# A change to a kernel

A Trainium2 kernel in raw Bass. Each change is traced through the code before it is run; then its result is given, and at the end why.

## The inputs

From the reference program:

~~~python
D_MODEL = 1024
BATCH = 1
SEQ = 2048
DEPTH = 1
DEC_BATCH = 8
DEC_SEQ = 1
PAST_LEN = 4096
PAGE_SIZE = 128
GLA_HEADS = 4
GLA_DV = D_MODEL // 2 // GLA_HEADS
GLA_DK = GLA_DV // 2
GLA_WIDTH = GLA_HEADS * GLA_DV
GLA_KWIDTH = GLA_HEADS * GLA_DK
GLA_RANK = 16
GLA_TAU = 16.0
GLA_CHUNK = 64
SWA_HEADS = 8
SWA_HD = 64
SWA_KV_HEADS = 2
SWA_GROUP = SWA_HEADS // SWA_KV_HEADS
SWA_WIDTH = SWA_HEADS * SWA_HD
SWA_KVWIDTH = SWA_KV_HEADS * SWA_HD
WINDOW = 128
MIX_WIDTH = GLA_WIDTH + SWA_WIDTH
EPS = 1e-6
NEG_INF = -1e30
SPLITS = (GLA_KWIDTH, GLA_KWIDTH, GLA_WIDTH, GLA_WIDTH, GLA_RANK,
          SWA_WIDTH, SWA_KVWIDTH, SWA_KVWIDTH, SWA_WIDTH)
IN_WIDTH = sum(SPLITS)
SPLIT_POINTS = [int(o) for o in np.cumsum(SPLITS)[:-1]]
kernel_name = "hymba_gla_swa_sink_step"
_drawn_inputs = setup_inputs
def setup_inputs(seed: int = 0) -> dict:
    key = jax.random.key(seed)
    ks = jax.random.split(key, 16)
    w_buf = min(WINDOW, PAST_LEN)
    f32 = jnp.float32
    return {
        "x_prompt": jax.random.normal(ks[0], (BATCH, SEQ, D_MODEL), f32),
        "x_sample": jax.random.normal(ks[1], (DEC_BATCH, DEC_SEQ, D_MODEL), f32),
        "state_gla": 0.5 * jax.random.normal(ks[2], (DEPTH, DEC_BATCH, GLA_HEADS, GLA_DK, GLA_DV), f32),
        "cache_win_k": jax.random.normal(ks[3], (DEPTH, DEC_BATCH, w_buf, SWA_KV_HEADS, SWA_HD), f32),
        "cache_win_v": jax.random.normal(ks[4], (DEPTH, DEC_BATCH, w_buf, SWA_KV_HEADS, SWA_HD), f32),
        "norm_in": 1.0 + 0.01 * jax.random.normal(ks[5], (DEPTH, D_MODEL), f32),
        "w_in": jax.random.normal(ks[6], (DEPTH, D_MODEL, IN_WIDTH), f32) * D_MODEL ** -0.5,
        "w_gate_up": jax.random.normal(ks[7], (DEPTH, GLA_RANK, GLA_KWIDTH), f32) * GLA_RANK ** -0.5,
        "b_gate": 0.1 * jax.random.normal(ks[8], (DEPTH, GLA_KWIDTH), f32),
        "gla_norm": 1.0 + 0.01 * jax.random.normal(ks[9], (DEPTH, GLA_DV), f32),
        "attn_sinks": 0.5 * jax.random.normal(ks[10], (DEPTH, SWA_HEADS), f32),
        "w_out": jax.random.normal(ks[11], (DEPTH, MIX_WIDTH, D_MODEL), f32) * MIX_WIDTH ** -0.5,
        "norm_f": 1.0 + 0.01 * jax.random.normal(ks[12], (D_MODEL,), f32),
    }
def setup_inputs(seed=0):
    import zlib
    import numpy as np
    out = dict(_drawn_inputs(seed))
    spreads = {}
    factors = {'norm_in': 3.645, 'gla_norm': 40.334, 'attn_sinks': 64.0, 'norm_f': 33.31}
    for name, (base, spread) in spreads.items():
        noise = np.random.default_rng([zlib.crc32(name.encode()), seed]).standard_normal(out[name].shape)
        drawn = base * np.exp(spread * noise) if base else spread * noise
        out[name] = __import__('jax').numpy.asarray(drawn.astype(out[name].dtype))
    for name, factor in factors.items():
        out[name] = (out[name] * factor).astype(out[name].dtype)
    return out
~~~

## The kernel

This version passes the check below. Parts that the changes do not touch are left out, as marked.

~~~python
from contextlib import ExitStack
import concourse.bass as bass
from concourse import mybir
F32 = mybir.dt.float32
F16 = mybir.dt.float16
BF16 = mybir.dt.bfloat16
I32 = mybir.dt.int32
ALU = mybir.AluOpType
ACT = mybir.ActivationFunctionType
AX = mybir.AxisListType
P = 128
D = 1024
# ... lines 13 to 19 left out
FT = HG * DK // P
KVH, GRP, HD = 2, 4, 64
# ... lines 22 to 42 left out
class Tile:
    def __init__(self, off, j=None):
        self.off, self.j = off, j
# ... lines 46 to 52 left out
    def static(self):
        return self.j is None
    @property
    def tokens(self):
        return NS if self.static and self.off == NT else P
    @property
    def sample(self):
        return self.static and self.off == NT
class Events:
    def __init__(self, sem, names):
        self.sem, self.names = sem, names
    def at(self, name, t):
        return t.n * len(self.names) + (self.names.index(name) + 1)
    def wait(self, eng, name, t):
        if not (t.static and t.off < 0):
            eng.wait_ge(self.sem, self.at(name, t))
class Ring:
    def __init__(self, banks, full, freed, order, tail=None, head=None):
        self.banks, self.full, self.freed, self.order = banks, full, freed, order
        self.tail = order if tail is None else tail
        self.head = [(u, n) for n in range(2) for u, _ in order] if head is None else head
# ... lines 74 to 77 left out
    def _in_head(self, t):
        return t.static and t.off < 2
    def bank(self, name, t):
        if self._in_head(t):
            return self.banks[self.head.index((name, t.off)) % 2]
        return self.banks[(len(self.order) * t.p + self._index(name, t)) % 2]
    def wait_full(self, eng, name, t):
        if self._in_head(t):
            eng.wait_ge(self.full, self.head.index((name, t.off)) + 1)
        else:
            eng.wait_ge(self.full, t.n * len(self.order) + (self._index(name, t) + 1))
    def wait_freed(self, eng, name, t):
        who = dict(self._list(t))[name]
        if self._in_head(t):
            before = self.head[:self.head.index((name, t.off)) + 1]
            eng.wait_ge(self.freed[who], sum(1 for u, _ in before if dict(self.order)[u] == who))
            return
        total = sum(1 for _, w in self.order if w == who)
        rank = [u for u, w in self._list(t) if w == who].index(name) + 1
        eng.wait_ge(self.freed[who], t.n * total + rank)
    def wait_free(self, eng, name, t):
        if self._in_head(t):
            i = self.head.index((name, t.off))
            if i >= 2:
                before, n = self.head[i - 2]
# ... lines 103 to 109 left out
def bcast(ap, axis, n):
    ap = ap.unsqueeze(axis)
    shape = list(ap.shape)
    shape[axis] = n
    return ap.broadcast_to(shape)
def hymba_step_kernel(nc, xT_d, xq_d, xsT_d, xs_d, w_d, gin_d, gout_d, wgu_d, bg_d, sink_d, normf_d, normfT_d,
                      state_d, kcT_d, vc_d, sinks_s_d, ident_d, tri_d, lvl_d, leafscan_d, band_d,
                      y_d, ys_d, Sp_d, kp_d, vp_d, Ss_d, ksT_d, vs_d):
    with ExitStack() as ctx:
        def sb(name, shape, dt=F32):
            return ctx.enter_context(nc.sbuf_tensor(name, shape, dt))
        def sem(name):
            return ctx.enter_context(nc.semaphore(name))
# ... lines 123 to 141 left out
        flex = sb("flex", [P, 8192])
        stage = [flex[:, 4096 * s:4096 * s + 4096] for s in range(2)]
        stage += [w[:, :, :].rearrange("p d c -> p (d c)").bitcast(F32) for w in (wo_hi, wo_lo)]
        at = [0]
        def part(n):
            at[0] += n
            return flex[:, at[0] - n:at[0]]
        xres = part(D)
        QE = part(4 * FT * P).rearrange("p (l f h c) -> p l f h c", l=4, f=FT, h=2)
        gates = part(D)
        PT = part(2 * 2 * P).rearrange("p (h k c) -> p h k c", h=2, k=2)
        KST = part(HG * DK)
        at[0] = 4096
        EX = part(8 * FT * P).rearrange("p (s f c) -> p s f c", s=8, f=FT)
        PR = part(2 * 2 * 2 * P).rearrange("p (s h c) -> p s h c", s=2, h=2)
        QL = part(FT * P).rearrange("p (f c) -> p f c", f=FT)
        AT = part(HG * P).rearrange("p (h c) -> p h c", h=HG)
        bsum = part(FT * P).rearrange("p (f c) -> p f c", f=FT)
        assert at[0] <= 8192
        lsum = sb("decay_sum_leaf", [P, FT, P])
        ogT_hi = sb("ogT_hi", [P, DT, P], F16)
        ogT_lo = sb("ogT_lo", [P, DT, P], F16)
# ... lines 164 to 170 stand in the diff
        leafscan = sb("leaf_scan", [P, 2, P])
        diag = sb("rstd_diag", [P, P])
        gin = sb("norm_in", [P, DT])
        gout = sb("gla_norm", [P, DT])
        wgu = sb("w_gate_up", [RANK, HG * DK])
        bg = sb("b_gate", [P, FT])
        sink = sb("sinks", [P, 8])
        nsink = sb("neg_sinks", [P, 8])
        wabs = sb("w_abs", [P, 2, DT])
        wcol = sb("w_col", [P, 4])
        gs = sb("w_scale", [P, 2, DT])
        inv = sb("inv_scale", [P, NG])
        invq = sb("inv_scale_q", [P, 2])
        ones = sb("ones", [P, 1])
        xst = sb("x_stat", [P, 2, 8])
        ost = sb("o_stat", [P, 8, HG])
        hst = sb("h_stat", [P, 8])
        wst = sb("win_stat", [P, 6, 8])
        amax = sb("row_max", [P, 4])
        isc = sb("row_unscale", [P, 2])
# ... lines 191 to 199 left out
        tail_out = sem("tail_out")
        w_row = sem("w_rowmax_done")
        w_max = sem("w_max_done")
        w_scaled = sem("w_scale_done")
        w_dve = sem("w_dve_steps")
        w_hi_done = sem("w_hi_done")
        w_lo_done = sem("w_lo_done")
        w_lo_pool = sem("w_lo_pool")
        w_in_place = sem("w_scaled_in_place")
        w_hi_pool = sem("w_hi_for_pool")
        first_in = sem("first_in")
        ones_set = sem("ones_set")
        init = sem("init_done")
        pj = Ring(banks[0:2], sem("proj_full"), {"act": sem("proj_freed_act"), "dve": sem("proj_freed_dve")},
                  [("bc", "dve"), ("gqk", "act"), ("sq", "act"), ("sklow", "dve"), ("gv", "dve"),
                   ("gg", "act"), ("sg", "act")],
                  [("bc", "dve"), ("gqk", "act"), ("sq", "act"), ("sklow", "dve"), ("gv", "dve"), ("low", "act"),
                   ("gates", "act"), ("z", "dve"), ("kt", "dve"), ("kv0", "dve"), ("kv1", "dve"), ("sc0", "dve"),
                   ("sc1", "dve"), ("kv2", "dve"), ("kv3", "dve"), ("pT", "dve"), ("pv", "dve"), ("o", "dve"),
                   ("ss", "dve"), ("y", "dve"), ("hs", "dve")],
# ... lines 220 to 226 stand in the diff
                  [("glT", "act"), ("z", "dve"), ("pt0", "dve"), ("pt1", "act"), ("pt2", "act"), ("pt3", "act"),
                   ("KST", "act"), ("SU", "dve"), ("og0", "dve"), ("og1", "dve")])
        act_u = Events(sem("act_norm"), ["ssq", "ln", "exp", "hi"])
        dve_u = Events(sem("dve_norm"), ["ms", "n0", "n1", "rstd", "diag", "lo"])
        act_g = Events(sem("act_gla"), ["az", "ez", "l1", "E"])
        dve_g = Events(sem("dve_gla"), ["mz", "la", "lc", "scan", "Q", "QF", "L16"])
# ... lines 233 to 240 stand in the diff
                                        "gsc1", "isc", "hms", "hn0", "hn1", "hr", "y"])
        act_o = Events(sem("act_out"), ["oss", "oln", "oexp", "hi0", "hi1", "hss", "hln", "hexp"])
        kT_in = sem("sample_keys_in")
        v_in = sem("sample_values_in")
        state_in = sem("sample_state_in")
        sx_in = sem("sample_x_in")
        smp = {"act": Events(sem("sample_act"), ["az", "ez", "l1", "a", "exp", "oln", "oexp", "hln", "hexp"]),
               "dve": Events(sem("sample_dve"), [
                   "mz", "km", "qz", "q2", "la", "kT", "qsz", "qs", "mx0", "mx", "nm", "esi", "sum", "den", "rden",
                   "pn", "sq", "n0", "n1", "rstd", "on", "gg", "am", "amc", "rsc", "rscs", "og", "hi", "lo",
                   "isc", "h0", "h1", "hsq", "hsum", "hn0", "hn1", "hr", "hn", "out"]),
               "pool": Events(sem("sample_pool"), ["am"])}
        w_at = [0]
        def wpart(n):
            w_at[0] += n
            return w_region[:, w_at[0] - n:w_at[0]]
        s_state = wpart(NS * FT * DV).rearrange("p (b f c) -> p b f c", b=NS, f=FT)
        s_kT = wpart(NS * P).rearrange("p (b c) -> p b c", b=NS)
        s_v = wpart(NS * P).rearrange("p (b c) -> p b c", b=NS)
        s_km = wpart(NS * HG * DK).rearrange("p (b c) -> p b c", b=NS)[0:NS]
# ... lines 261 to 284 left out
        def head(u, i):
            return (u // 2 * 2 + i) * KVH + u % 2
# ... lines 287 to 306 left out
        def _(sp):
            def load_x(t):
                n = t.tokens
                if not (t.static and t.off < 1):
# ... lines 311 to 316 left out
                if not (t.static and t.off < 1):
# ... lines 318 to 335 left out
            for dst, src in ((gout[:, :], gout_d), (wgu[:, :], wgu_d), (bg[:, :], bg_d), (sink[:, :], sink_d), (normf[:, :], normf_d),
                             (leafmask[:, :], tri_d), (lvlmask[:, :, :], lvl_d), (leafscan[:, :, :], leafscan_d),
                             (band[:, :, :], band_d), (s_sink[:, 0:1], sinks_s_d),
# ... lines 339 to 345 left out
            def body(t):
                n = t.tokens
                if not (t.static and t.off == 0):
                    sp.wait_ge(y_out, t.n * 16)
                sp.dma_start(xres, xq_d[bass.ds(t.n, 1)].rearrange("a p c -> (a p) c")).then_inc(xres_in, 16)
                if not (t.static and t.off + 2 > NT):
# ... lines 352 to 386 left out
        def _(pe):
# ... lines 388 to 413 left out
            def proj(t, name):
                if t.static and t.off <= 1:
# ... lines 416 to 419 left out
                dve_u.wait(pe, "lo", t)
                bank = pj.bank(name, t)
                if name == "gqk":
                    mm = features(t, bank, 0, COL[name], 4)
                elif name == "sq":
                    mm = features(t, bank, 0, COL[name], 4)
                elif name == "gates":
                    mm = features(t, bank, 0, COL["gg"], DT, step=NS)
                elif name == "sklow":
                    features(t, bank, 0, COL[name], 1)
                    mm = rows(t, bank, P, COL[name] + P, P + RANK)
                else:
                    mm = rows(t, bank, 0, COL[name], 512)
                mm.then_inc(pj.full, 1)
            def scores(t, pair):
                units = [f"s{2 * pair + h}" for h in range(KVH)]
                for name in units:
                    at_ring.wait_free(pe, name, t)
                if pair == 0:
                    pj.wait_freed(pe, "sq", t)
# ... lines 440 to 461 stand in the diff
                        c = (2 * i + kb) * P
                        tp = nc.tensor.transpose(bank[:, c:c + P], PR[:, u % 2, i, kb * P:kb * P + P], ident[:, :])
                tp.then_inc(tr.full, 1)
            def values(t, u):
                if u == 0 and not (t.static and t.off == 0):
                    dve_o.wait(pe, "sg", t + -1)
                tr.wait_freed(pe, f"pt{u}", t)
                h = u % 2
                for i in range(2):
                    c = (u // 2 * 2 + i) * P + h * HD
                    for kb in range(2):
                        mm = nc.tensor.matmul(accS[:, c:c + HD], PT[:, i, kb, :],
                                              vwin[:, t.p, kb, h * HD:h * HD + HD], start=kb == 0, stop=kb == 1)
                mm.then_inc(pe_pv.sem, 1)
            def turn_low(t):
                tr.wait_free(pe, "glT", t)
                pj.wait_freed(pe, "sklow", t)
                nc.tensor.transpose(tr.bank("glT", t)[0:RANK, 0:P], glow[:, t.p, :], ident[:, :]).then_inc(tr.full, 1)
            def gate_up(t):
                tr.wait_free(pe, "z", t)
# ... lines 482 to 487 left out
            def leaf_scores(t):
                for h in range(2):
                    at_ring.wait_free(pe, f"leaf{h}", t)
                dve_g.wait(pe, "QF", t)
                for f in range(FT):
                    for h in range(2):
                        r = h * DK
                        mm = nc.tensor.matmul(at_ring.bank(f"leaf{h}", t)[:, f * P:f * P + P],
                                              EX[r:r + DK, S_LEAFK, f, :], QL[r:r + DK, f, :], start=True, stop=True)
                        if f == FT - 1:
                            mm.then_inc(at_ring.full, 1)
            def level_scores(t, name, l0):
                at_ring.wait_free(pe, name, t)
                bank = at_ring.bank(name, t)
                for l in range(2):
                    for f in range(FT):
                        c = (l * FT + f) * P
                        mm = nc.tensor.matmul(bank[:, c:c + P], EX[:, l0 + l, f, :],
                                              QE[:, l0 + l, f].rearrange("p h c -> p (h c)"), start=True, stop=True)
                mm.then_inc(at_ring.full, 1)
            def turn_keys(t):
                tr.wait_free(pe, "KST", t)
                dve_g.wait(pe, "QF", t)
                for f in range(FT):
                    tp = nc.tensor.transpose(tr.bank("KST", t)[:, f * P:f * P + P], EX[:, S_STATE, f, :], ident[:, :])
                tp.then_inc(tr.full, 1)
            def gla_out(t):
                if not (t.static and t.off == 0):
                    dve_o.wait(pe, "gg", t + -1)
                    tr.wait_freed(pe, "SU", t + -1)
                at_ring.wait_freed(pe, "L2", t)
                pj.wait_freed(pe, "gv", t)
                for f in range(FT):
                    nc.tensor.matmul(accG[:, f * 2 * DV:(f + 1) * 2 * DV], EX[:, S_INTER, f, :],
                                     S_bd[:, f].rearrange("p h c -> p (h c)"), start=f == 0, stop=False,
                                     skip_group_check=True)
                for h in range(HG):
                    mm = nc.tensor.matmul(accG[:, h * DV:h * DV + DV], AT[:, h, :],
                                          gv[:, t.p, h * DV:h * DV + DV], start=False, stop=h == HG - 1,
                                          skip_group_check=True)
# ... lines 528 to 537 left out
            def turn_out(t, g):
# ... lines 539 to 543 left out
                for k in range(4):
                    c = (4 * g + k) * P
                    tp = nc.tensor.transpose(bank[:, k * P:k * P + n], gates[0:n, c:c + P], ident[0:n, 0:n])
                tp.then_inc(tr.full, 1)
            def out_proj(t, g):
                n = t.tokens
                name = f"y{g}"
                at_ring.wait_free(pe, name, t)
                if g == 0:
                    tr.wait_freed(pe, "og1", t)
                    if t.static and t.off == 0:
# ... lines 555 to 557 left out
                split_product(at_ring.bank(name, t)[0:n, :],
                              [(ogT_hi[:, f, 0:n], ogT_lo[:, f, 0:n], wo_hi[:, f, c:c + 512], wo_lo[:, f, c:c + 512])
                               for f in range(DT)]).then_inc(at_ring.full, 1)
# ... lines 561 to 564 left out
            def s_turn_low():
                bank = s_begin("low")
                pj.wait_freed(pe, "sklow", S)
                nc.tensor.transpose(bank[0:RANK, 0:NS], glow[0:NS, S.p, :], ident[0:NS, 0:NS]).then_inc(pj.full, 1)
# ... lines 569 to 575 left out
            def s_turn_keys():
                bank = s_begin("kt")
                for f in range(FT):
                    tp = nc.tensor.transpose(bank[0:NS, f * P:f * P + P], gk[:, S.p, f, 0:NS], ident[:, :])
# ... lines 580 to 596 left out
            def s_turn_probs():
                bank = s_begin("pT")
                after(pe, "dve_pn")
                for b in range(NS):
                    tp = nc.tensor.transpose(bank[:, 8 * b:8 * b + 8], s_p[:, b, :], ident[0:8, 0:8])
# ... lines 602 to 634 left out
            for name, n in pj.head[:-4]:
# ... lines 636 to 639 left out
            pe.wait_ge(init, 1)
            def body(t):
                nxt = t + 1
                early = t.static and t.off == 0
                turn_low(t)
                if early:
# ... lines 646 to 652 left out
                if early:
# ... lines 654 to 660 left out
                if not early:
# ... lines 662 to 671 left out
                if not early:
# ... lines 673 to 679 left out
                if not (t.static and t.off + 2 > NT):
# ... lines 681 to 728 left out
        def _(act):
# ... lines 730 to 733 left out
            def norm_rows(t):
# ... lines 735 to 738 left out
                nc.scalar.activation(s[:, 3:4], s[:, 2:3], ACT.Exp, scale=-0.5).then_inc(act_u.sem, 1)
            def split_u(t):
                n = t.tokens
                pj.wait_freed(act, "bc", t)
                if not (t.static and t.off < 2):
                    pj.wait_full(act, "sg", t + -2)
                nc.scalar.copy(u_hi[:, t.p, :, 0:n], xT[:, :, 0:n]).then_inc(act_u.sem, 1)
            def take_qk(t):
# ... lines 747 to 749 left out
                nc.scalar.activation(gq[:, t.p, :, 0:n], bank[:, 0:2, 0:n], ACT.Identity, scale=invq[:, 0:1])
                nc.scalar.activation(gk[:, t.p, :, 0:n], bank[:, 2:4, 0:n], ACT.Identity,
                                     scale=inv[:, 0:1]).then_inc(pj.freed["act"], 1)
            def take_sq(t):
# ... lines 754 to 756 left out
                nc.scalar.activation(sq[:, t.p, :, 0:n], bank[:, :, 0:n], ACT.Identity,
                                     scale=invq[:, 1:2]).then_inc(pj.freed["act"], 1)
            def take_gate(t, g):
                n, name = t.tokens, ("gg", "sg")[g]
                pj.wait_full(act, name, t)
                if g == 0 and not (t.static and t.off == 0):
                    tr.wait_full(act, "og1", t + -1)
                nc.scalar.activation(gates[0:n, g * 512:g * 512 + 512], pj.bank(name, t)[0:n, :], ACT.Silu,
                                     scale=inv[0:n, 4 + g:5 + g]).then_inc(pj.freed["act"], 1)
            def take_low(t):
                tr.wait_full(act, "glT", t)
                nc.scalar.copy(glT[:, :], tr.bank("glT", t)[0:RANK, 0:P]).then_inc(tr.freed["act"], 1)
            def log_gate(t):
                tr.wait_freed(act, "z", t)
                nc.scalar.activation(EX[:, 1], EX[:, 0], ACT.Abs).then_inc(act_g.sem, 1)
                act_g.wait(act, "az", t)
                nc.scalar.activation(EX[:, 1], EX[:, 1], ACT.Exp, scale=-1.0).then_inc(act_g.sem, 1)
                act_g.wait(act, "ez", t)
                nc.scalar.activation(EX[:, 1], EX[:, 1], ACT.Ln, bias=1.0).then_inc(act_g.sem, 1)
            def decays(t):
                dve_g.wait(act, "scan", t)
                nc.scalar.activation(EX[:, S_INTER], bsum[:, :, :], ACT.Exp, scale=1 / TAU)
                nc.scalar.activation(dec[:, :].unsqueeze(2), bsum[:, :, P - 1:P], ACT.Exp, scale=1 / TAU)
                pool_g.wait(act, "D", t)
# ... lines 781 to 799 stand in the diff
                nc.scalar.copy(PT[:, :, :, :].rearrange("p a b c -> p (a b c)"),
                               tr.bank(f"pt{f}", t)[:, :]).then_inc(tr.freed["act"], 1)
            def sink_term(t):
                dve_w.wait(act, "esi", t)
                nc.scalar.activation(wst[:, 2, :], wst[:, 2, :], ACT.Exp).then_inc(act_w.sem, 1)
            def take_kst(t):
                tr.wait_full(act, "KST", t)
                nc.scalar.copy(KST[:, :], tr.bank("KST", t)[:, 0:2 * P]).then_inc(tr.freed["act"], 1)
            def head_norm(t):
                n = t.tokens
                pe_o.wait(act, "o", t)
                for h in range(HG):
                    sq_ = nc.scalar.activation(junk[0:n, h * DV:h * DV + DV], accG[0:n, h * DV:h * DV + DV], ACT.Square,
                                               accum_out=ost[0:n, 0, h:h + 1])
                sq_.then_inc(act_o.sem, 1)
                dve_o.wait(act, "oms", t)
                nc.scalar.activation(ost[0:n, 2, :], ost[0:n, 1, :], ACT.Ln).then_inc(act_o.sem, 1)
                act_o.wait(act, "oln", t)
                nc.scalar.activation(ost[0:n, 3, :], ost[0:n, 2, :], ACT.Exp, scale=-0.5).then_inc(act_o.sem, 1)
            def take_out(t, g):
# ... lines 820 to 823 left out
            def final_norm(t):
                n = t.tokens
                at_ring.wait_freed(act, "y1", t)
# ... lines 827 to 831 left out
                nc.scalar.activation(hst[0:n, 3:4], hst[0:n, 2:3], ACT.Exp, scale=-0.5).then_inc(act_o.sem, 1)
            def split_w(g):
# ... lines 834 to 838 left out
                for d in range(DVE_TILES[g]):
                    h = nc.scalar.activation(hi[:, d], src[:, d], ACT.Identity, scale=gs[:, g % 2, d:d + 1])
                h.then_inc(w_hi_done, 1)
                for d in range(DVE_TILES[g], DT):
                    h = nc.scalar.activation(src[:, d], src[:, d], ACT.Identity, scale=gs[:, g % 2, d:d + 1])
# ... lines 844 to 849 left out
            def s_low():
                pj.wait_full(act, "low", S)
                nc.scalar.copy(glT[:, 0:NS], pj.bank("low", S)[0:RANK, 0:NS]).then_inc(pj.freed["act"], 1)
            def s_take_gates():
                pj.wait_full(act, "gates", S)
                bank = pj.bank("gates", S)[:, 0:DT * NS].rearrange("p (d b) -> p d b", d=DT)
                nc.scalar.activation(s_gates[:, 0:4], bank[:, 0:4], ACT.Silu, scale=inv[:, 4:5])
                nc.scalar.activation(s_gates[:, 4:8], bank[:, 4:8], ACT.Silu, scale=inv[:, 5:6]
                                     ).then_inc(pj.freed["act"], 1)
                nc.scalar.preload_act_table_set(LOG_EXP_SET)
            def s_log_gate():
# ... lines 861 to 863 left out
                s_step(s_z[:, 1], s_z[:, 1], ACT.Exp, scale=-1.0)
                after(act, "act_ez")
                s_step(s_z[:, 1], s_z[:, 1], ACT.Ln, bias=1.0)
            def s_decay():
                after(act, "dve_la")
                s_step(s_z[:, 4], s_z[:, 3], ACT.Exp, scale=1 / TAU)
            def s_probs():
                after(act, "dve_esi")
                pj.wait_freed(act, "sc1", S)
                nc.scalar.activation(s_p, s_p, ACT.Exp)
                s_step(s_st[:, 3, :], s_st[:, 2, :], ACT.Exp)
            def s_rsqrt(x, ln, out, ready, names):
# ... lines 876 to 878 left out
                s_step(out, ln, ACT.Exp, scale=-0.5)
            for dst, src in ((ident[:, :], ident_d), (gin[:, :], gin_d)):
# ... lines 881 to 885 left out
            for g in range(NG):
                if g == NG - 1:
# ... lines 888 to 890 left out
                    probs(Tile(0), 0)
                    probs(Tile(0), 1)
# ... lines 893 to 905 left out
            def body(t):
                nxt = t + 1
                early = t.static and t.off == 0
                if not early:
# ... lines 910 to 912 left out
                    probs(t, 0)
                    probs(t, 1)
                    take_sq(nxt)
                decays(t)
                if early:
                    act.wait_ge(w_lo_done, NG)
                    act.wait_ge(w_lo_pool, NG)
                probs(t, 2)
                take_pt(t, 1)
                probs(t, 3)
# ... lines 923 to 925 left out
                if early:
# ... lines 927 to 930 left out
                if not (t.static and t.off + 2 > NT):
# ... lines 932 to 935 left out
                if not (t.static and t.off + 2 > NT):
# ... lines 937 to 940 left out
                if not (t.static and t.off + 2 > NT):
# ... lines 942 to 948 left out
            probs(t, 0)
            probs(t, 1)
            take_sq(S)
            decays(t)
            probs(t, 2)
            take_pt(t, 1)
            probs(t, 3)
# ... lines 956 to 971 left out
        def _(dve):
            V = nc.vector
            def rsqrt_step(ev, names, a, y0, tmp, y, t, gain=1.0):
# ... lines 975 to 979 left out
                V.scalar_tensor_tensor(out=y, in0=tmp, scalar=1.5 * gain, in1=y0, op0=ALU.add,
                                       op1=ALU.mult).then_inc(ev.sem, 1)
                ev.wait(dve, names[2], t)
            def mean_square(t):
                s = xst[0:t.tokens, t.p]
                act_u.wait(dve, "ssq", t)
                V.tensor_scalar(s[:, 1:2], s[:, 0:1], 1.0 / D, EPS, ALU.mult, ALU.add).then_inc(dve_u.sem, 1)
            def norm_x(t):
# ... lines 988 to 990 left out
                if not (t.static and t.off == 0):
                    pj.wait_full(dve, "bc", t + -1)
                V.tensor_scalar(diag[0:n, 0:n], ident[0:n, 0:n], s[:, 5:6], None, ALU.mult).then_inc(dve_u.sem, 1)
            def scale_u(t):
# ... lines 995 to 997 left out
                V.tensor_tensor(xT[:, :, 0:n], xT[:, :, 0:n], bcast(pj.bank("bc", t)[:, 0:n], 1, DT),
                                ALU.mult).then_inc(pj.freed["dve"], 1)
# ... lines 1000 to 1004 left out
            def take_kv(t):
# ... lines 1006 to 1014 left out
                V.tensor_scalar(glow[0:n, t.p, :], bank[0:n, 2 * P:2 * P + RANK], inv[0:n, 2:3], None,
                                ALU.mult).then_inc(pj.freed["dve"], 1)
            def take_gv(t):
                n = t.tokens
                pj.wait_full(dve, "gv", t)
                V.tensor_scalar(gv[0:n, t.p, :], pj.bank("gv", t)[0:n, :], inv[0:n, 3:4], None,
                                ALU.mult).then_inc(pj.freed["dve"], 1)
            def take_z(t):
                tr.wait_full(dve, "z", t)
                bank = tr.bank("z", t)
                for f in range(FT):
                    z = V.tensor_scalar(EX[:, 0, f, :], bank[:, f * P:f * P + P], bg[:, f:f + 1], None, ALU.add)
                z.then_inc(tr.freed["dve"], 1)
                tr.wait_freed(dve, "z", t)
                V.tensor_scalar(EX[:, 2], EX[:, 0], 0.0, None, ALU.min).then_inc(dve_g.sem, 1)
            def sums(t):
# ... lines 1031 to 1036 left out
                for f in range(FT):
                    V.tensor_tensor_scan(bsum[:, f, :], leafscan[:, 0, :], EX[:, 2, f, :], 0.0, ALU.mult, ALU.add)
                    sc = V.tensor_tensor_scan(lsum[:, f, :], leafscan[:, 1, :], EX[:, 3, f, :], 0.0, ALU.mult, ALU.add)
                sc.then_inc(dve_g.sem, 1)
            def factors(t):
                act_g.wait(dve, "E", t)
                for l, s in enumerate(LEVELS):
                    for h in range(2):
                        r = h * DK
                        late = lambda ap: ap.rearrange("p f (b c) -> p f b c", c=2 * s)[:, :, :, s:2 * s]
                        V.tensor_tensor(QE[r:r + DK, l, :, h, :].rearrange("p f (b c) -> p f b c", c=s),
# ... lines 1048 to 1051 left out
                V.tensor_tensor(EX[:, 0:6], EX[:, 0:6], bcast(gk[:, t.p], 1, 6), ALU.mult).then_inc(dve_g.sem, 1)
            def assemble_leaves(t):
                for h in range(2):
                    at_ring.wait_full(dve, f"leaf{h}", t)
                    V.tensor_tensor(heads_of(h), at_ring.bank(f"leaf{h}", t)[:, 0:FT * P].rearrange(
                        "p (f c) -> p f c", f=FT), bcast(leafmask[:, :], 1, FT), ALU.mult
                                    ).then_inc(at_ring.freed["dve"], 1)
            def assemble_levels(t):
                at_ring.wait_freed(dve, "leaf1", t)
                at_ring.wait_full(dve, "L1", t)
                lv = at_ring.bank("L1", t)[:, :].rearrange("p (l h c) -> p l h c", l=2, h=HG)
                V.tensor_copy(AT[0:64, :, 64:128], lv[0:64, 0])
                V.tensor_copy(AT[0:32, :, 32:64], lv[0:32, 1, :, 0:32])
                V.tensor_copy(AT[64:96, :, 96:128], lv[64:96, 1, :, 32:64]).then_inc(at_ring.freed["dve"], 1)
                at_ring.wait_freed(dve, "L1", t)
                at_ring.wait_full(dve, "L2", t)
                if not (t.static and t.off == 0):
                    pe_pv.wait(dve, "pv3", t + -1)
                V.tensor_copy(kwin[:, 1 - t.p, 0:P], kwin[:, t.p, P:2 * P])
                masked_copy(t, 2).then_inc(dve_g.sem, 1)
                dve_g.wait(dve, "L16", t)
                V.tensor_copy(vwin[:, 1 - t.p, 0, :], vwin[:, t.p, 1, :]).then_inc(win_kept.sem, 1)
                masked_copy(t, 3).then_inc(at_ring.freed["dve"], 1)
            def heads_of(h):
                return AT.rearrange("p (f h) c -> p f h c", h=2)[:, :, h, :]
            def masked_copy(t, l):
                s = LEVELS[l]
                return V.copy_predicated(
                    AT.rearrange("p h (b c) -> p h b c", c=2 * s)[:, :, :, s:2 * s],
                    bcast(lvlmask[:, l, :].bitcast(I32).rearrange("p (b c) -> p b c", c=s), 1, HG),
                    at_ring.bank("L2", t)[:, (l - 2) * 256:(l - 1) * 256].rearrange(
                        "p (h b c) -> p h b c", h=HG, c=s))
            def update_state(t):
                tr.wait_full(dve, "SU", t)
                bank = tr.bank("SU", t)
                for h in range(HG):
                    r, f = DK * (h % 2), h // 2
                    s = S_bd[r:r + DK, f, h % 2, :]
# ... lines 1090 to 1104 stand in the diff
                    pe_pv.wait(dve, f"pv{f - 1}", t)
                elif not (t.static and t.off == 0):
                    pe_pv.wait(dve, "pv3", t + -1)
# ... lines 1108 to 1114 stand in the diff
                dve_w.wait(dve, "den", t)
                V.reciprocal(wst[:, 5, :], wst[:, 4, :]).then_inc(dve_w.sem, 1)
            def gate_window(t):
                n = t.tokens
                pool_w.wait(dve, "gs", t)
                pe_pv.wait(dve, "pv3", t)
                V.tensor_tensor(gates[0:n, 512:1024], gates[0:n, 512:1024], accS[0:n, :], ALU.mult
                                ).then_inc(dve_o.sem, 1)
                dve_o.wait(dve, "sg", t)
                V.tensor_reduce(amax[0:n, 0:1], gates[0:n, 512:1024], AX.X, ALU.max, apply_absolute_value=True
                                ).then_inc(dve_o.sem, 1)
            def mean_heads(t):
                o = ost[0:t.tokens]
                act_o.wait(dve, "oss", t)
                V.tensor_scalar(o[:, 1, :], o[:, 0, :], 1.0 / DV, EPS, ALU.mult, ALU.add).then_inc(dve_o.sem, 1)
            def gate_gla(t):
                n = t.tokens
                o = ost[0:n]
                act_o.wait(dve, "oexp", t)
                rsqrt_step(dve_o, ["on0", "on1", "orstd"], o[:, 1, :], o[:, 3, :], o[:, 4, :], o[:, 5, :], t)
# ... lines 1135 to 1140 left out
            def scale_rows(t):
# ... lines 1142 to 1144 left out
                V.tensor_reduce(a[:, 1:2], gates[0:n, 0:512], AX.X, ALU.max, apply_absolute_value=True
# ... lines 1146 to 1157 left out
            def take_out(t, g):
# ... lines 1159 to 1161 left out
                V.tensor_tensor(ogT_lo[:, 4 * g:4 * g + 4, 0:n], bank[:, :, 0:n], ogT_hi[:, 4 * g:4 * g + 4, 0:n],
                                ALU.subtract).then_inc(tr.freed["dve"], 1)
            def residual(t, groups=range(OUT_GROUPS)):
# ... lines 1165 to 1167 left out
                for g in groups:
                    at_ring.wait_full(dve, f"y{g}", t)
                    x = xres[0:n, g * 512:g * 512 + 512]
                    V.scalar_tensor_tensor(out=x, in0=at_ring.bank(f"y{g}", t)[0:n, :], scalar=isc[0:n, g:g + 1],
                                           in1=x, op0=ALU.mult, op1=ALU.add).then_inc(at_ring.freed["dve"], 1)
            def final_norm(t):
# ... lines 1174 to 1176 left out
                V.tensor_scalar(h[:, 1:2], h[:, 0:1], 1.0 / D, EPS, ALU.mult, ALU.add).then_inc(dve_o.sem, 1)
# ... lines 1178 to 1183 left out
            def max_w(g):
# ... lines 1185 to 1188 left out
                V.tensor_reduce(wabs[:, s, :], staged(g), AX.X, ALU.max, apply_absolute_value=True).then_inc(w_dve, 1)
# ... lines 1190 to 1192 left out
                V.tensor_reduce(wcol[:, 0:1], wabs[:, s, :], AX.X, ALU.max, apply_absolute_value=True
# ... lines 1194 to 1216 left out
            def s_freed(ins):
                ins.then_inc(pj.freed["dve"], 1)
            def s_take_z():
                pj.wait_full(dve, "z", S)
                for f in range(FT):
                    z = V.tensor_scalar(s_z[:, 0, f, :], pj.bank("z", S)[:, f * NS:f * NS + NS], bg[:, f:f + 1], None,
                                        ALU.add)
# ... lines 1224 to 1226 left out
            def s_take_keys():
# ... lines 1228 to 1230 left out
                s_done(V.tensor_tensor(s_km, bcast(s_kt, 1, NS), bcast(ident[0:NS, 0:NS], 2, HG * DK), ALU.mult))
# ... lines 1232 to 1251 left out
            def s_row_max():
                for i in range(2):
                    pj.wait_full(dve, f"sc{i}", S)
                    s_done(V.tensor_reduce(s_st[:, 0, 4 * i:4 * i + 4], pj.bank(f"sc{i}", S)[0:8, :].rearrange(
                        "p (b c) -> p b c", b=4), AX.X, ALU.max, negate=True))
# ... lines 1257 to 1259 left out
                for i in range(2):
                    s_freed(V.tensor_tensor(s_p[:, 4 * i:4 * i + 4, :], pj.bank(f"sc{i}", S)[0:8, :].rearrange(
                        "p (b c) -> p b c", b=4), bcast(s_st[:, 1, 4 * i:4 * i + 4], 2, P), ALU.add))
                s_done(V.tensor_scalar(s_st[:, 2, :], s_st[:, 1, :], s_sink[:, 0:1], None, ALU.add))
            def s_normalise():
                after(dve, "act_exp")
                s_done(V.tensor_reduce(s_st[:, 4, :], s_p, AX.X, ALU.add))
                after(dve, "dve_sum")
                s_done(V.tensor_tensor(s_st[:, 5, :], s_st[:, 4, :], s_st[:, 3, :], ALU.add))
# ... lines 1269 to 1271 left out
                s_done(V.tensor_tensor(s_p, s_p, bcast(s_st[:, 6, :], 2, P), ALU.mult))
            def s_states(r):
# ... lines 1274 to 1277 left out
                for b in range(2):
                    for f in range(FT):
                        s = s_state[:, 2 * r + b, f, :]
                        c = (2 * b + f) * DV
                        up = V.scalar_tensor_tensor(out=s, in0=s, scalar=s_z[:, 4, f, 2 * r + b:2 * r + b + 1],
                                                    in1=pj.bank(f"kv{r}", S)[:, c:c + DV], op0=ALU.mult, op1=ALU.add)
# ... lines 1284 to 1295 left out
            def s_squares():
# ... lines 1297 to 1302 left out
                s_freed(V.tensor_scalar(s_on[:, 1, :], pj.bank("ss", S)[:, 0:NS * HG], 1.0 / DV, EPS, ALU.mult,
                                        ALU.add))
# ... lines 1305 to 1312 left out
            def s_split_out():
                after(dve, "dve_gg")
                pj.wait_freed(dve, "pv", S)
                s_done(V.tensor_reduce(s_am[:, 0, :], s_og.rearrange("p d b -> p b d"), AX.X, ALU.max,
# ... lines 1317 to 1324 left out
                s_done(V.tensor_tensor(s_og, s_og, bcast(s_am[:, 4, :], 1, DT), ALU.mult))
# ... lines 1326 to 1330 left out
            def s_residual():
# ... lines 1332 to 1334 left out
                s_freed(V.tensor_tensor(s_y, pj.bank("y", S)[:, 0:DT * NS].rearrange("p (d b) -> p d b", d=DT),
                                        bcast(s_am[:, 5, :], 1, DT), ALU.mult))
                pj.wait_freed(dve, "y", S)
                half = DT // OUT_GROUPS
                for g in range(OUT_GROUPS):
                    k = slice(g * half, g * half + half)
                    s_done(V.scalar_tensor_tensor(out=s_y[:, k], in0=s_y[:, k],
                                                  scalar=inv[:, len(GROUPS) + g:len(GROUPS) + g + 1], in1=s_x[:, k],
                                                  op0=ALU.mult, op1=ALU.add))
# ... lines 1344 to 1346 left out
                s_done(V.tensor_reduce(s_hn[:, 0, :], s_h2.rearrange("p d b -> p b d"), AX.X, ALU.add))
                pj.wait_full(dve, "hs", S)
                s_freed(V.tensor_scalar(s_hn[:, 1, :], pj.bank("hs", S)[:, 0:NS], 1.0 / D, EPS, ALU.mult, ALU.add))
            def s_final_norm():
# ... lines 1351 to 1353 left out
                s_done(V.tensor_tensor(s_y, s_y, bcast(s_hn[:, 5, :], 1, DT), ALU.mult))
                after(dve, "dve_hn")
                s_done(V.tensor_tensor(s_y, s_y, bcast(normfT[:, :], 2, NS), ALU.mult))
# ... lines 1357 to 1362 left out
            scale_w(0)
            split_u(Tile(0))
            max_w(1)
            for g in range(NG):
                if g == NG - 1:
                    dve.wait_ge(w_lo_done, g)
                    dve.wait_ge(w_lo_pool, g)
                    take_z(Tile(0))
                    row_max(Tile(0), 0)
                    row_max(Tile(0), 1)
                    sums(Tile(0))
                lo_w(g, 0, 2)
                if g + 1 < NG:
                    scale_w(g + 1)
                lo_w(g, 2, DVE_TILES[g])
                if g == 2:
                    split_u(Tile(1))
                if g + 2 < NG:
                    max_w(g + 2)
                if g == 0:
# ... lines 1383 to 1389 stand in the diff
                    V.memset(vwin[:, 0, 0, :], 0.0)
                    V.memset(S_bd[:, :, :, :], 0.0).then_inc(init, 1)
                    norm_x(Tile(1))
                    scale_u(Tile(1))
                if g == 2:
                    take_kv(Tile(0))
                if g == 4:
                    take_gv(Tile(0))
                    take_kv(Tile(1))
                if g == 5:
                    take_gv(Tile(1))
            dve.wait_ge(w_lo_done, NG)
            dve.wait_ge(w_lo_pool, NG)
            V.memset(QE, 0.0)
            def body(t):
                nxt = t + 1
                early = t.static and t.off == 0
                if not early:
                    take_z(t)
                    row_max(t, 0)
                    row_max(t, 1)
                    sums(t)
                take_pt(t, 0)
                row_max(t, 2)
                row_max(t, 3)
                factors(t)
                if not early:
                    take_kv(nxt)
                assemble_leaves(t)
                denominators(t)
                assemble_levels(t)
                if not early:
                    take_gv(nxt)
                if not (t.static and t.off + 2 > NT):
                    mean_square(t + 2)
                gate_window(t)
                mean_heads(t)
                update_state(t)
                gate_gla(t)
                scale_rows(t)
                take_out(t, 0)
                take_out(t, 1)
                if not (t.static and t.off + 2 > NT):
                    norm_x(t + 2)
                if not (t.static and t.off + 2 > NT):
                    scale_u(t + 2)
                    split_u(t + 2)
                residual(t)
# ... lines 1438 to 1441 left out
            row_max(t, 0)
            row_max(t, 1)
# ... lines 1444 to 1446 left out
            row_max(t, 2)
            row_max(t, 3)
# ... lines 1449 to 1482 left out
        def _(pool):
# ... lines 1484 to 1503 left out
            def gates_over_sums(t):
                dve_w.wait(pool, "rden", t)
                pj.wait_freed(pool, "sg", t)
                g = gates[:, 512:1024].rearrange("p (h c) -> p h c", h=8)
                G.tensor_tensor(g, g, bcast(wst[:, 5, :], 2, HD), ALU.mult).then_inc(pool_w.sem, 1)
# ... lines 1509 to 1516 left out
            def body(t):
                if not (t.static and t.off == 0):
# ... lines 1519 to 1531 left out
def kernel(**inputs):
# ... lines 1533 to 1557 left out
    band = np.stack([np.where(ok, 0.0, -1e30), np.where(ok & (key >= P), 0.0, -1e30)], 1)
    arrays = {
# ... lines 1560 to 1575 left out
        "ident": np.eye(P, dtype=np.float32),
# ... lines 1577 to 1579 left out
        "band": band.astype(ml_dtypes.bfloat16),
# ... lines 1581 to 1602 left out
~~~

## The check

Each version is built for the chip and then run in the instruction-level simulator with its race detector on. The run must end, and the outputs must be finite and agree with the reference within bounds. A version can fail by a data race, a semaphore race, a deadlock, NaN or inf, wrong values, a read of memory that it has not written, or a refusal by the build. The simulator fills memory that was never written with NaN and refuses most reads of bytes that still belong to an earlier tile.

## Change 1, to the kernel above

~~~diff
--- before.py
+++ after.py
@@ -164,7 +164,6 @@
         junk = sb("junk", [P, D], BF16)
         glT = sb("g_lowT", [RANK, P])
         ident = sb("ident", [P, P])
-        ident_b = sb("ident_bf16", [P, P], BF16)
         band = sb("band_bf16", [P, 2, 2 * P], BF16)
         leafmask = sb("leaf_mask", [P, P])
         lvlmask = sb("level_mask", [P, 4, DK])
@@ -220,7 +219,7 @@
                   [("bc", 0), ("gqk", 0), ("bc", 1), ("sq", 0), ("sklow", 0), ("gqk", 1), ("sq", 1), ("gv", 0),
                    ("sklow", 1), ("gv", 1), ("gg", 0), ("sg", 0), ("gg", 1), ("sg", 1)])
         at_ring = Ring(banks[2:4], sem("attn_full"), {"act": sem("attn_freed_act"), "dve": sem("attn_freed_dve")},
-                       [("s0", "act"), ("s1", "act"), ("s2", "act"), ("s3", "act"),
+                       [("s0", "dve"), ("s1", "dve"), ("s2", "dve"), ("s3", "dve"),
                         ("leaf0", "dve"), ("leaf1", "dve"), ("L1", "dve"), ("L2", "dve"),
                         ("y0", "dve"), ("y1", "dve")])
         tr = Ring(banks[4:6], sem("turn_full"), {"act": sem("turn_freed_act"), "dve": sem("turn_freed_dve")},
@@ -233,8 +232,8 @@
         pool_g = Events(sem("pool_gla"), ["D"])
         pool_w = Events(sem("pool_win"), ["gs"])
         win_kept = Events(sem("window_kept"), ["win"])
-        dve_w = Events(sem("dve_win"), ["mx0", "nm0", "mx1", "nm1", "mx2", "nm2", "mx3", "nm3", "esi", "den", "rden"])
-        act_w = Events(sem("act_win"), ["es"])
+        dve_w = Events(sem("dve_win"), ["esi", "den", "rden"])
+        act_w = Events(sem("act_win"), ["p0", "p1", "p2", "p3", "es"])
         pe_pv = Events(sem("pe_pv"), ["pv0", "pv1", "pv2", "pv3"])
         pe_o = Events(sem("pe_gla_out"), ["o"])
         dve_o = Events(sem("dve_out"), ["sg", "amw", "oms", "on0", "on1", "orstd", "gg", "am", "amc", "rsc", "gsc0",
@@ -440,22 +439,18 @@
                     pj.wait_freed(pe, "sklow", t)
                     if not (t.static and t.off == 0):
                         win_kept.wait(pe, "win", t + -1)
-                first = 1 if t.static and t.off == 0 else 0
-                for name in units:
-                    nc.tensor.matmul(at_ring.bank(name, t)[:, :].rearrange("p (h c) -> p h c", h=2), ident_b[:, :],
-                                     bcast(band[:, first], 1, 2), start=True, stop=False, skip_group_check=True)
                 for i in range(2):
                     for h, name in enumerate(units):
                         r = h * HD
                         mm = nc.tensor.matmul(at_ring.bank(name, t)[:, i * 2 * P:(i + 1) * 2 * P],
                                               sq[r:r + HD, t.p, 2 * pair + i, :], kwin[r:r + HD, t.p, :],
-                                              start=False, stop=True, skip_group_check=True)
+                                              start=True, stop=True)
                         if i == 1:
                             mm.then_inc(at_ring.full, 1)
             def turn_probs(t, u):
                 name = f"pt{u}"
                 tr.wait_free(pe, name, t)
-                at_ring.wait_freed(pe, f"s{u}", t)
+                act_w.wait(pe, f"p{u}", t)
                 bank = tr.bank(name, t)
                 for i in range(2):
                     for kb in range(2):
@@ -781,19 +776,13 @@
                 nc.scalar.activation(EX[:, S_LEAFK], EX[:, S_LEAFQ], ACT.Exp, scale=-1 / TAU)
                 nc.scalar.activation(EX[:, 0:5], EX[:, 0:5], ACT.Exp, scale=1 / TAU)
                 nc.scalar.activation(EX[:, S_LEAFQ], EX[:, S_LEAFQ], ACT.Exp, scale=1 / TAU).then_inc(act_g.sem, 1)
-            def probs(t, f):
-                name = f"s{f}"
-                bank = at_ring.bank(name, t)
-                dve_w.wait(act, f"nm{f}", t)
-                if f >= 2:
-                    tr.wait_full(act, f"pt{f - 2}", t)
-                elif not (t.static and t.off == 0):
-                    tr.wait_full(act, f"pt{f + 2}", t + -1)
+            def probs(t, u):
+                at_ring.wait_freed(act, f"s{u}", t)
                 for i in range(2):
-                    k = head(f, i)
-                    e = nc.scalar.activation(PR[:, f % 2, i, :], bank[:, i * 2 * P:(i + 1) * 2 * P], ACT.Exp,
+                    k = head(u, i)
+                    e = nc.scalar.activation(PR[:, u % 2, i, :], PR[:, u % 2, i, :], ACT.Exp, scale=-1.0,
                                              bias=wst[:, 0, k:k + 1], accum_out=wst[:, 1, k:k + 1])
-                e.then_inc(at_ring.freed["act"], 1)
+                e.then_inc(act_w.sem, 1)
             def take_pt(t, f):
                 tr.wait_full(act, f"pt{f}", t)
                 pe_pv.wait(act, f"pv{f - 1}", t)
@@ -1090,15 +1079,20 @@
                     up = V.scalar_tensor_tensor(out=s, in0=s, scalar=dec[r:r + DK, f:f + 1],
                                                 in1=bank[r:r + DK, f * DV:f * DV + DV], op0=ALU.mult, op1=ALU.add)
                 up.then_inc(tr.freed["dve"], 1)
-            def row_max(t, f):
-                at_ring.wait_full(dve, f"s{f}", t)
-                k = head(f, 0)
-                V.tensor_reduce(wst[:, 3, k:k + 3:2],
-                                at_ring.bank(f"s{f}", t)[:, :].rearrange("p (h c) -> p h c", h=2),
-                                AX.X, ALU.max, negate=True).then_inc(dve_w.sem, 1)
-                dve_w.wait(dve, f"mx{f}", t)
-                V.tensor_tensor(wst[:, 0, k:k + 3:2], wst[:, 3, k:k + 3:2], nsink[:, k:k + 3:2],
-                                ALU.min).then_inc(dve_w.sem, 1)
+            def row_max(t, u):
+                at_ring.wait_full(dve, f"s{u}", t)
+                if u >= 2:
+                    tr.wait_full(dve, f"pt{u - 2}", t)
+                elif not (t.static and t.off == 0):
+                    tr.wait_full(dve, f"pt{u + 2}", t + -1)
+                first = 1 if t.static and t.off == 0 else 0
+                V.tensor_copy(wst[:, 3, u:u + 1], nsink[:, u:u + 1])
+                for i in range(2):
+                    k = head(u, i)
+                    m = V.tensor_tensor_reduce(PR[:, u % 2, i, :], at_ring.bank(f"s{u}", t)[:, i * 2 * P:(i + 1) * 2 * P],
+                                               band[:, first], -1.0, nsink[:, k:k + 1], ALU.add, ALU.min,
+                                               wst[:, 0, k:k + 1])
+                m.then_inc(at_ring.freed["dve"], 1)
             def take_pt(t, f):
                 tr.wait_full(dve, f"pt{f}", t)
                 if f > 0:
@@ -1108,7 +1102,7 @@
                 V.tensor_copy(PT[:, :, :, :].rearrange("p a b c -> p (a b c)"),
                               tr.bank(f"pt{f}", t)[:, :]).then_inc(tr.freed["dve"], 1)
             def denominators(t):
-                dve_w.wait(dve, "nm3", t)
+                at_ring.wait_freed(dve, "s3", t)
                 V.tensor_tensor(wst[:, 2, :], wst[:, 0, :], sink[:, :], ALU.add).then_inc(dve_w.sem, 1)
                 act_w.wait(dve, "es", t)
                 V.tensor_tensor(wst[:, 4, :], wst[:, 1, :], wst[:, 2, :], ALU.add).then_inc(dve_w.sem, 1)
@@ -1383,7 +1377,6 @@
                     mean_square(Tile(1))
                 if g == 1:
                     dve.wait_ge(const_in, 16 * 11)
-                    V.tensor_copy(ident_b[:, :], ident[:, :])
                     V.tensor_scalar(s_sink[:, 1:2], s_sink[:, 0:1], -1.0, None, ALU.mult)
                     V.tensor_scalar(nsink[:, :], sink[:, :], -1.0, None, ALU.mult)
                     V.memset(kwin[:, 0, 0:P], 0.0)
~~~

### Trace

1. Hunks in order.
 - `ident_b` is removed: 256 bytes per partition less.
 - `at_ring`: owner of s0..s3 goes from "act" to "dve".
 - `dve_w` shrinks to esi, den, rden; `act_w` grows to p0..p3, es.
 - `scores`: the band matmul goes; each score matmul has `start=True, stop=True`.
 - `turn_probs` waits `act_w` p{u}.
 - `probs` works in place on PR with `scale=-1.0` and increments `act_w`.
 - `row_max` becomes a copy into `wst[:, 3, u]` plus two `tensor_tensor_reduce` instructions that write PR and `wst[:, 0, k]`.
 - `denominators` waits for s3 freed.
 - The `ident_b` fill is dropped.

2. Is `ident_b` still read? Its printed readers were the band matmuls, which are removed. Every printed transpose uses `ident`. The space sum only falls.

3. Ring counts. All ten names of `at_ring` now belong to dve. `wait_freed` inside the head (offsets 0 and 1) counts names up to the one asked for: tile 0 s0 is 1, s3 is 4, leaf0 is 5, y1 is 10; tile 1 s0 is 11. For a middle tile n it is 10n + rank, so s0 at n=5 is 51. The DVE increments once in each `row_max` (only `m.then_inc`), once per leaf, at L1, at L2, and per y. Its body order is row_max 0, 1, 2, 3, `assemble_leaves`, `assemble_levels`, `residual`: ring order. For tile 0, row_max 0 and 1 stand in the weight loop and 2 and 3 in `body`, still in order. No printed line waits on the act counter under one of these names except through `dict(self.order)`, which now gives dve. Some lines of `wait_free` are left out. The counts agree.

4. `act_w` counts: five per tile, p0=5n+1 to es=5n+5. Does act issue `sink_term` after `probs(t, 3)`? Its place is left out. In the old code `sink_term` needed esi, which came after `assemble_leaves`; that needed leaf1's matmul, which needed s3 freed by `probs(t, 3)`. So in the passing code `sink_term` had to follow probs 3, and the diff moves no call. The increments are in listed order. `dve_w` likewise: esi and den in `denominators`, then rden, three per tile. `gates_over_sums` waits by name, so it follows the new numbers.

5. Score matmuls. Each s bank gets two, at columns 0..255 and 256..511. With `start=True` on the second, the bank's has_written bits are cleared, but the Trainium skill's PSUM page says bits and not data are cleared. The first half is complete after one matmul, so nothing needs adding later. Row tiles 0..63 and 64..127 write different banks (s0 and s1). s2 waits for s0 freed, s3 for s1 freed, and the freeing DVE read is now the only reader, since `probs` no longer touches the bank. No bank is shared at one time.

6. Arithmetic. The call names scale -1.0, initial scalar `nsink[:, k:k+1]`, op0 add, op1 min. Read as out = (in0 + in1) × scale and a minimum seeded by the scalar, PR = -(s + band), and `wst[:, 0, k]` = min(-sink, min PR) = -max(sink, max). Then `probs` gives exp(-PR + wst0) = exp(s + band - max). Masked places: PR = 1e30, exp gives 0. The old row 0 was min(-max, nsink), the same number. Heads: `head(0, i)` is 0, 2; `head(1, i)` is 1, 3; `head(2, i)` is 4, 6; `head(3, i)` is 5, 7, so all eight columns are written. `first` is 1 only for tile 0, as in the removed lines. The Trainium skill does not say how this instruction orders scale and reduction; this remains a risk.

7. Legality. in0 is fp32 in PSUM, in1 is bf16 in SBUF, so there is one PSUM tensor input. Shapes are [128, 256] on all three; PR has c = 1024/4 = 256. The output is fp32 SBUF, and the pointer scalar is [P, 1] fp32. All start at partition 0, so the skill's VectorE rule about two SBUF inputs in different quadrants is not met. Whether the builder takes an AP as the seed cannot be read here.

8. Who writes the new operands first? `band` is a DMA; the DVE waits `const_in` for 16*11 at g == 1. Ten transfers are printed in that list with room for the eleventh, and the loop's end is left out. `nsink` is written by DVE at g == 1. Is a same-engine read unordered? Before row_max(Tile(0), 0), `take_z` does `tr.wait_freed(dve, "z", t)`, an increment by a later DVE instruction, so `nsink` has completed.

9. The odd line `V.tensor_copy(wst[:, 3, u:u + 1], nsink[:, u:u + 1])`: row 3 had one printed reader, the removed `tensor_tensor`. The copy is initialised and idle; its overwrite one tile later follows many DVE self-waits.

10. PR reuse. PR[0] at u=2 was last read by transpose pt0; `row_max` waits `pt0` full. At u=0 of tile 1 it waits pt2 of tile 0. Transpose pt{u} waits p{u}, so act's in-place exp is done too. Within one tile, exp waits s{u} freed, set by the second reduce, which covers the first. Chain closed both ways.

11. PR in tile 0 lies in `flex` columns 6144..7167, inside stage 1. It is now DVE that first writes there. The DVE waits `w_lo_done` and `w_lo_pool` for g, then runs `take_z` and `sums`, which already write EX and `bsum` in the same stage (bsum at 7936..8191). The same guard covers the stage readers.

12. `wst` hazards. Row 0 read by act as bias in `probs(t, 0)`: the overwrite in row_max(t+1, 0) waits pt2 of t, after p2, so past p0. Row 1 rewritten by `probs(t+1, 0)`: it waits s0 freed of t+1, which the DVE issues after den, and later DVE increments cover it. `denominators` waits s3 freed before reading row 0, and es before reading row 1, which covers p3.

13. Deadlock. row_max(t, 2) waits pt0, already awaited by `take_pt(t, 0)`. row_max(t, 3) newly waits pt1 on DVE, before `factors`. pt1 needs p1, which needs row_max 1, issued earlier, and z freed. Could PE place pt1 behind work needing QF? Old act freed s3 only after `take_pt(t, 1)`, and leaf1 needs s3 freed, so `turn_probs(t, 1)` precedes `leaf_scores` on PE. `turn_keys` comes later in the ring as well. Act reaches p1 before `decays`. s2 and s3 scores need only row_max 0 and 1. A remaining possibility is a projection of the next tile needing `take_kv(nxt)` placed on PE before pt1; "gg" would be that one. The PE body order is left out, so no cycle is shown.

14. Removed waits. Act no longer waits pt{f-2}; its PR write is ordered through DVE (step 10). DVE no longer waits mx and nm on itself; the s3 wait restores that ahead of `denominators`.

15. Weighing. Counts, banks, masks and reuse close on printed lines. The riskiest new access is DVE's write of PR while PE may still transpose it, closed by `tr.wait_full(dve, f"pt{u - 2}", t)` and its u + 2 twin. Open are the instruction's exact semantics and acceptance, and the unseen PE order around pt1. The forecast is that the version passes.

Verdict before the run: it passes the check (chance of passing: 75 in 100).

### Result

The version failed with a data race.

~~~text
RaceCondition: Single-core race (core 0)
WRITE(flex) without proper synchronization with prior op WRITE(flex) which is DVE instruction #140, but this WRITE is only synchronized with DVE instructions through #139.
Prior Instruction I-5185 : DVE Memset wait:S[w_lo_pool]>=8 out=[dt.float32@flex_set+1024:[[8192, 128], [1, 1024]]] mode=Const constant=0 
Current Instruction I-5199 : DVE TensorTensor wait:S[act_gla]>=4 out=[dt.float32@flex_set+1024:[[8192, 64], [128, 2], [1, 64]]] in=[dt.float32@gla_q_set+64:[[512, 64], [128, 2], [1, 64]], dt.float32@flex_set+4160:[[8192, 64], [128, 2], [1, 64]]] op=AluOpType.mult 
~~~

## Trying a fix

DVE instruction #140 is `V.memset(QE, 0.0)`, with the wait `w_lo_pool` >= 8; QE starts at column 1024 of `flex`. The current write, with `act_gla` >= 4 (tile 0's "E"), is the first QE product in `factors`. It is ordered only through #139: "E" rests on `sums`, issued before the memset, and pt0, s2 and s3 rest on `row_max` 0 and 1, also earlier. The old `row_max` 2 and 3 issued `dve_w.wait(dve, f"mx{f}", t)` on a reduction behind the memset. Change 1 removed that self-wait; the replacement in `denominators` comes after `factors`. A repair needs a DVE wait on a DVE increment behind the memset. Putting it at the end of `row_max` restores the dropped order for every caller, the last tile's calls included.

~~~diff
--- before.py
+++ after.py
@@ -1094,4 +1094,5 @@
                                                wst[:, 0, k:k + 1])
                 m.then_inc(at_ring.freed["dve"], 1)
+                at_ring.wait_freed(dve, f"s{u}", t)
             def take_pt(t, f):
                 tr.wait_full(dve, f"pt{f}", t)
~~~

For tile 0, `row_max` 2 now waits for count 3 of the DVE freed semaphore, posted by its own second reduction behind the memset, so `factors` follows #140. The wait asks only for an increment already issued on the same engine, so it adds no cycle and changes no count; later tiles ask for 10n + u + 1. What remains is the reduction's scale semantics and any later race that this stop hid. A pass is likely. Chance of passing: 82 in 100.

The patched version passed the check.

The run confirms that a DVE wait on its own s{u} increments orders the memset before `factors`; the patched version was not run on a chip. The fault is cured with more order than needed: four self-waits per tile, where one in tile 0, behind the memset and before `factors`, would answer the message. The try's "needs" is too strict: an increment on the memset itself, with a wait for it before `factors`, would also order the two writes. The try's account of pt0, s2 and s3 rests on PE lines that are left out, and it omits pt1, for which `row_max` 3 also waits; the limit of #139 in the message shows that none of these waits covers the memset. The s3 wait in `denominators` is now redundant. The lines of change 1 stay, but four self-waits per tile return, on the ring's semaphore.

## Why change 1 failed

The rule, taken from the message and the pass of the patch, is that in the check DVE issue order alone does not order two writes; a wait that rests on a compute instruction's own increment, or on that of a later compute instruction of the same engine, covers that instruction. Before the change, the `mx2` and `mx3` self-waits in `row_max` covered the memset, which increments nothing itself.

On a chip, harm is unlikely (not run). Seven DVE instructions stand between the two writes, and the queue is strict FIFO. The Trainium skill's VectorE page measured that one intervening operation removes a stale read; that measurement is of a read after a write.

The trace in hindsight. Step 14 went wrong: "DVE no longer waits mx and nm on itself; the s3 wait restores that ahead of `denominators`." It looked only at `denominators`, although `factors` stands before `denominators` in `body`. Listing the DVE stream from `V.memset(QE, 0.0)` through `take_pt(t, 0)`, `row_max(t, 2)`, `row_max(t, 3)` to `factors(t)` would have shown a memset with no increment and no remaining wait that follows from a later DVE increment.

Step 11 checked `PR`, `EX` and `bsum` in stage 1 but never `QE`, the target of the memset, which lies in stage 0. Step 15's claim that reuse closes on printed lines therefore fails for `QE`. Step 9 holds for its copy, because self-waits such as `at_ring.wait_freed(dve, "leaf1", t)` remain in each tile, but none of them stands between the memset and `factors`.

Step 13 traced why s2, s3, pt0 and pt1 do not depend on later work, for deadlock. The same chain suggests that they give no cover to the memset; with the PE order left out, it is the message that settles it. Step 6's reading of the reduce fits the patched version, which keeps it unchanged and passes.

To carry over. When a change removes an engine's wait on its own semaphore, list the earlier instructions on that engine that the wait covered, and for each find a remaining wait, direct or through another engine, or an explicit drain, that covers it before a conflicting access to its bytes, also for buffers that the change does not mention.
